# A change to a kernel

A Trainium2 kernel in raw Bass. Each change is traced through the code before it is run; then its result is given, and at the end why.

## The inputs

From the reference program:

~~~python
D_MODEL = 1024
BATCH = 1
SEQ = 256
DEPTH = 2
PLE_DIM = 256
N_HEADS = 16
HEAD_DIM = 64
ATT_DIM = N_HEADS * HEAD_DIM
NSA_KV_HEADS = 4
NSA_KV_DIM = NSA_KV_HEADS * HEAD_DIM
CMP_BLOCK = 32
CMP_STRIDE = 16
CMP_HIDDEN = 256
SEL_BLOCK = 64
SEL_TOPN = 16
WINDOW = 512
NSA_Q_BLOCK = 64
NSA_PROJ = ATT_DIM + 6 * NSA_KV_DIM + 3 * N_HEADS
MOBA_KV_HEADS = 4
MOBA_KV_DIM = MOBA_KV_HEADS * HEAD_DIM
MOBA_BLOCK = 256
MOBA_TOPK = 3
MOBA_Q_BLOCK = 16
N_GROUPS = 4
EXPERTS_PER_GROUP = 8
N_EXPERTS = N_GROUPS * EXPERTS_PER_GROUP
TOPK_IN_GROUP = 2
D_EXPERT = 128
NORM_EPS = 1e-6
FORCED_SCORE = 1e9
DEPTH_2 = 1
D_MIX = D_MODEL
D_POOL = D_MIX // 2
D_ATTN = D_MIX - D_POOL
POOL_WINDOWS = (2, 4, 8, 16)
N_POOL_GROUPS = len(POOL_WINDOWS)
POOL_GROUP_DIM = D_POOL // N_POOL_GROUPS
N_HEADS_2 = D_ATTN // HEAD_DIM
DILATION_PAIRS = ((128, 1), (512, 4), (2048, 16))
Q_BLOCK = 128
D_PROJ_IN = D_POOL + 3 * D_ATTN
D_FF = 2816
N_MOD = 9
EPS = 1e-6
_drawn_inputs = setup_inputs
def setup_inputs(seed=0):
    out = dict(first_inputs(seed))
    for name, value in second_inputs(seed + 1).items():
        if name != "x":
            out[name + "_2"] = value
    return out
def setup_inputs(seed=0):
    import zlib
    import numpy as np
    out = dict(_drawn_inputs(seed))
    spreads = {}
    factors = {'ln_ple': 2.721,
     'a_ck_pos': 4.009,
     'k_norm_shared': 3.111,
     'b_q_norm': 2.934,
     'moe_b_expert': 3.181,
     'b_ada_2': 4.014,
     'g_ffn1_2': 8.0,
     'g_mix_2': 6.733,
     'pool_scale_2': 8.0,
     'g_ffn2_2': 8.0}
    for name, (base, spread) in spreads.items():
        noise = np.random.default_rng([zlib.crc32(name.encode()), seed]).standard_normal(out[name].shape)
        drawn = base * np.exp(spread * noise) if base else spread * noise
        out[name] = jnp.asarray(drawn.astype(out[name].dtype))
    for name, factor in factors.items():
        out[name] = (out[name] * factor).astype(out[name].dtype)
    return out
~~~

## The kernel

This version passes the check below. Parts that the changes do not touch are left out, as marked.

~~~python
import collections
import math
from contextlib import ExitStack
import numpy as np
import concourse.bass as bass
from concourse import mybir
ALU = mybir.AluOpType
ACT = mybir.ActivationFunctionType
F32 = mybir.dt.float32
F32R = mybir.dt.float32r
AX = mybir.AxisListType.X
P = 128
D = 1024
TT = 2
# ... lines 15 to 25 left out
    at = 0
# ... lines 27 to 39 left out
    def up(self, name, *labels, by=1):
        self.count[name] += by
        for label in labels:
            self.value[label] = (self.handles[name], self.count[name])
        return self.handles[name]
    def restart(self):
        self.count, self.dry = {n: 0 for n in self.handles}, False
    def at(self, *label):
        if self.dry:
            return self.value.get(label, (self.handles["full"], 1))
        return self.value[label]
# ... lines 51 to 79 left out
def plan_stream(w):
# ... lines 81 to 137 left out
    chunks, loads, first = [], [], {}
# ... lines 139 to 150 left out
def program(nc, d, out, plan, first_chunk):
    with ExitStack() as ctx:
        def sb(name, shape, dt=F32):
            return ctx.enter_context(nc.sbuf_tensor(name, shape, dt))
        def ap(t, at, n, parts=P):
            return t[0:parts, at:at + n]
# ... lines 157 to 159 left out
        H = sb("H", [P, TT, D])
        XN = sb("XN", [P, TT, D])
# ... lines 162 to 165 left out
        TT_ = sb("TT", [P, 768], F32R)
        GI = sb("GI", [1, 2], mybir.dt.int32)
        AR = sb("AR", [P, 11008])
# ... lines 169 to 173 left out
        S = sb("S", [P, 640])
        iota = sb("iota", [P, 8])
        C = sb("C", [P, NCOL])
        epsc = sb("epsc", [P, 1])
# ... lines 178 to 193 left out
        names += ["x0", "x1", "gain", "cols", "kr", "ct", "pl", "br", "lm", "wp", "ag", "gf", "out00", "out01", "out10", "out11"]
        names += ["full", "whi", "wlo", "xraw", "act", "xsplit", "dve", "hnew", "hpool", "pool"]
        G = Signals({n: ctx.enter_context(nc.semaphore("s_" + n)) for n in names})
        up, at = G.up, G.at
# ... lines 198 to 202 left out
        def rs(t):
            return S[:, 6 + t:7 + t]
        def tok(t):
            return slice(128 * t, 128 * t + 128)
        def half(hf):
            return slice(512 * hf, 512 * hf + 512)
        def heads(v):
            return v.rearrange("p (h e) -> p h e", e=64)
        def two(v):
            return v.rearrange("p (a n) -> p a n", a=2)
        XNF = XN[:, :, :].rearrange("p a n -> p (a n)")
        PB = [ap(AR, 768 * i, 768) for i in range(3)]
        PT = [ap(AR, 2304 + 384 * i, 384) for i in range(4)]
        SQ = two(ap(AR, 2304, 1024))
        QN = two(ap(AR, 3840, 2048))
        KV = two(ap(AR, 5888, 3072))
        KS = [v.rearrange("p (g n) -> p g n", g=8) for v in (HT[:, :, :, :].rearrange("p a b n -> p (a b n)"), KL[:, :])]
        GT = two(S[:, 64:160])
        KB = TT_[:, 0:120].rearrange("p (g a n) -> p g a n", g=4, a=2)
        KK = [XNF[:, 1024 * i:1024 * i + 1024].rearrange("p (g n) -> p g n", g=4) for i in range(2)]
        BL = [ap(AR, 1024 * i, 1024).rearrange("p (t n) -> p t n", t=16) for i in range(2)]
        FL = ap(AR, 3328, 256)
        HR = ap(AR, 3328, 480).rearrange("p (a g n) -> p a g n", a=2, g=4)
        HTS = [two(S[:, 176 + 120 * i:296 + 120 * i]) for i in range(2)]
        CS = XNF[:, 0:480].rearrange("p (a h n) -> p a h n", a=2, h=16)
        PCT = QN[0:120, 1, 0:512]
        kc, s60 = VBK[0:60, 0, 0:64], S[0:60, 476:477]
        cm = two(S[:, 542:574])
        ss = two(S[:, 160:176])
        ss2 = two(S[:, 160:168])
        qss = two(S[:, 510:542])
        Z = two(ap(AR, 3840, 4096))
        AG = XNF[:, 0:1536].rearrange("p (g n) -> p g n", g=4)
        WP = AR[:, 10496:11008].rearrange("p (g n) -> p g n", g=4)
# ... lines 237 to 246 left out
        def p_of(m, t):
            return two(PB[m % 3][:, 0:512] if t else PB[m % 3][:, 512:768])
        def stat(m):
            s = 12 + 12 * (m % 4)
            return two(S[:, s:s + 4]), two(S[:, s + 4:s + 8]), two(S[:, s + 8:s + 12])
# ... lines 252 to 258 left out
        SG = [ap(AR, 256 * i, 256) for i in range(2)]
        HID = ap(AR, 512, 1024).rearrange("p (j a n) -> p j a n", j=2, a=2)
        ACC = [ap(AR, at_, 1024) for at_ in (9984, 9984, 1536, 2560, 1536, 2560, 1536, 9216, 2560)]
        XSH, XSL = (v[:, :].rearrange("p (t n) -> p t n", t=8) for v in (XHT, XLT))
        GAR = two(TT_[:, :])
# ... lines 264 to 267 left out
        YH, YL = KL[:, 0:1024], KL[:, 1024:2048]
        R = ap(AR, 6144, 1600)
        PL = ap(AR, 7744, 512)
        BR = AR[0:1, 6144:7168]
# ... lines 272 to 277 stand in the diff
        def rows_of(name, t, k):
            return H[:, t, k:D:8] if name == "mix0" else H[:, t, 128 * k:128 * k + 128]
        def by_group(t, hf):
            return H[:, t, half(hf)].rearrange("p (k n) -> p k n", k=4)
# ... lines 282 to 288 left out
        for name, n in (("L", 36), ("mg", 1), ("sg", 1), ("gx", 4), ("og", 4), ("g_eq", 4), ("g_t", 4), ("g_m", 1), ("sel", 32), ("x", 8),
# ... lines 290 to 292 left out
            v = two(R[:, at_:at_ + 2 * n])
# ... lines 294 to 301 left out
        for stage in ("ffn1", "ffn2"):
            for j in range(12):
                ada_due[stage, j] = [q // 4 for q in ada_quarters(stage, j - 1) if q % 4 == 3] if j else []
        POOLED = {"ffn1": (1,), "o2": (1,), "ffn2": ()}
        SHIFTED, WHOLE = ("ffn1", "mix2", "ffn2"), ("mix0", "nsa", "moba", "mixer")
        def h_labels(stage):
            return [("h", stage, t, hf) for t in range(TT) for hf in range(2)]
        def tensor_program(e):
# ... lines 310 to 328 left out
            def weights(halved=False):
                k = split_no[next_chunk()]
                e.wait_ge(*(at("wlo half", k) if halved else at("wlo", k)))
# ... lines 332 to 338 left out
                e.matmul(o, ah, bh, start=start, stop=False)
                e.matmul(o, ah, bl, start=False, stop=False)
                return e.matmul(o, al, bh, start=False, stop=stop)
# ... lines 342 to 350 stand in the diff
            def turn_half(name, t, a, stage, by):
                e.wait_ge(*at("h", stage, t, a))
                b = bank("fm", name, t, a, by=by, of=(2 * t, 2 * t + 1))
                for u in range(4):
                    ins = e.transpose(b[:, tok(u)], H[:, t, 512 * a + 128 * u:512 * a + 128 * u + 128], ID)
                ins.then_inc(up("full", ("fm", name, t, a)))
            def turn_rows(name, js, ready, of=tuple(range(8))):
                banks = [bank("fm", name, j, by=[("xs", name, 2 * j + 1)], of=of) for j in js]
                for t in range(TT):
                    e.wait_ge(*at(*ready[t]))
# ... lines 361 to 376 left out
            def narrow_rows(name, n, by, of=tuple(range(8))):
                b = bank("rows", name, by=by, of=of)
                e.wait_ge(*at("nr", name))
                for t in range(TT):
                    ins = e.matmul(b[:, n * t:n * t + n], NR[0:2 * n, tok(t)], col(f"sum{n}", 0, n)[0:2 * n, :], start=True, stop=True)
# ... lines 382 to 420 left out
            def first_products(x, pair, part, label, between=None):
                c = []
                for t in range(TT):
                    for i in range(2):
# ... lines 425 to 428 left out
                        for u in range(4):
                            e.wait_ge(*at("xs", x, t, 4 * i + u))
                            if t == 0 and u == 0:
                                e.wait_ge(*(at("wlo half", k) if i and k in halves else at("wlo", k)))
# ... lines 433 to 447 left out
            first = {}
# ... lines 449 to 532 left out
            def ada_sum(part, of=tuple(range(8))):
                e.wait_ge(*at("ada", part))
                if part % 3 == 2:
                    for hf in range(2):
                        b = bank("ada", part, hf, by=[("gate", part, hf)], of=of)
                        e.matmul(b[:, :], ones[:, :], ACC[part][:, half(hf)], start=True, stop=True).then_inc(up("full", ("adasum", part, hf)))
# ... lines 539 to 630 left out
            def experts(l, stage):
# ... lines 632 to 661 left out
                def ranks():
                    og = RV["og"]
                    b = bank("rank", l, by=[("rk", l)], of=(2,))
                    e.wait_ge(*at("first", l, "og"))
# ... lines 666 to 735 left out
                def down(s):
                    x = STEPS[s - 1][0]
                    first, last = s in (1, 8, 16), s in (7, 15, 19)
# ... lines 739 to 837 left out
            def nsa():
# ... lines 839 to 923 left out
                def ready(i):
# ... lines 925 to 932 left out
            def moba():
# ... lines 934 to 941 left out
                def ready(i):
# ... lines 943 to 948 left out
            def mixer(stage):
                def project_z(c):
                    project(("z", c), "mix2", lambda t: [("z", c, t)])
                def pool_mean(g, of):
                    b = bank("pm", g, by=[("pm", g)], of=of)
                    e.matmul(b[:, 0:256], Z[:, 0, tok(g)], AG[:, g, 0:256], start=True, stop=False)
                    e.matmul(b[:, 128:256], Z[:, 1, tok(g)], AG[:, g, 256:384], start=False, stop=True).then_inc(up("full", ("pm_full", g)))
# ... lines 956 to 964 left out
                project(("z", 3), "mix2", lambda t: [("z", 3, t)], between=lambda: turn_heads("zq", Z[:, :, 512:1024], range(8), [("z", 1, 1)]))
# ... lines 966 to 982 left out
                def ready(i):
                    turned = [("lo", "zq", 2 * i), ("lo", "zk", 2 * i)] if i % 2 == 0 else []
                    return turned + ([("tl",), ("z", 3, 1)] if i == 0 else [])
                attention("mixer", mix_pairs, keys, 4, ready, {0: pool_first, 1: pool_second, 2: pool_third}, stage="o2")
# ... lines 987 to 997 left out
            gated("ffn1", 11, ffn_view, "ffn1", "mix2")
            mixer("ffn1")
            out_project("o2", "mixer", (7,), "ffn2")
            gated("ffn2", 11, ffn_view, "ffn2")
# ... lines 1002 to 1019 left out
        def scalar_program(e):
            chunks = Ahead()
            def split(ns):
                for n in ns:
# ... lines 1024 to 1027 left out
                    e.activation(wh[:, k % WBUF, :], ring[:, n % RING, :], ACT.Copy, scale=1.0).then_inc(up("whi", ("whi", k)))
# ... lines 1029 to 1031 left out
            def split_half(n, x, b):
# ... lines 1033 to 1038 left out
                e.activation(h, r, ACT.Copy, scale=1.0).then_inc(up("whi", ("whi", k) if x else ("whi half", k)))
            def warm(name):
                e.activation(S[:, 9:10], epsc[:, 0:1], ACT.Sqrt, scale=1.0).then_inc(up("act", ("warm", name)))
            def squares(name, t, ready, halves_=(0, 1)):
                for hf in halves_:
# ... lines 1044 to 1052 stand in the diff
                    squares(name, t, lambda hf: ready(t, hf))
                roots(name)
            def roots(name):
                e.wait_ge(*at("ms", name))
                e.activation(S[:, 4:6], S[:, 4:6], ACT.Sqrt, scale=1.0 / D, bias=epsc[:, 0:1]).then_inc(up("act", ("rms", name)))
            def high_all(name, gain, groups):
                for i in groups:
                    if i % 2 == 0:
                        e.wait_ge(*at("fm", name, i // 2))
                    e.activation(XH[:, i, :], ps("fm", name, i // 2)[:, 256 * (i % 2):256 * (i % 2) + 256], ACT.Copy,
                                 scale=gain[:, i:i + 1]).then_inc(up("xraw", ("xh", name, i)))
            def router_high(name, n, c):
                e.wait_ge(*at("land", c))
                e.activation(router(n, 0), ring[:, c % RING, 0:8 * n].rearrange("p (t n) -> p t n", t=8), ACT.Copy, scale=1.0).then_inc(up("act", ("rwh", name)))
            def narrow_out(name, n):
                e.wait_ge(*at("narrow", name))
                e.activation(NR[0:2 * n, :], ps("narrow", name)[0:2 * n, 0:256], ACT.Copy, scale=1.0).then_inc(up("act", ("nr", name)))
            def turned(name, t, i):
                if i % 4 == 0:
                    e.wait_ge(*at("fm", name, t, i // 4))
                return ps("fm", name, t, i // 4)[:, tok(i % 4)]
            def high_rows(name, t, gain, groups=range(8)):
                for i in groups:
                    src = turned(name, t, i)
                    e.activation(XH[:, i, tok(t)], src, ACT.Copy, scale=gain[:, i:i + 1]).then_inc(up("xraw", ("xh", name, t, i)))
            def shifted_rows(name, t, gain, bias, groups):
                for i in groups:
                    src = turned(name, t, i)
# ... lines 1081 to 1094 stand in the diff
                shifted_rows(name, 0, gain, bias, range(4))
            def end(name, stage, gain, bias):
                n, b = *chunks.due(AHEAD), 1 if name == "mix2" else 2
# ... lines 1098 to 1105 stand in the diff
                for j, n in by_pairs(heads):
                    e.wait_ge(*at("th", name, j))
                    for u in range(2):
                        r = slice(64 * u, 64 * u + 64)
                        src = ps("th", name, j)[r, 0:256 * n].rearrange("p (a n) -> p a n", a=n)
                        for p in (0, 64) if both else (64 * u,):
                            ins = e.activation(dst(j + u, n)[p:p + 64], src, ACT.Copy, scale=gain if isinstance(gain, float) else gain[r, :])
                    ins.then_inc(up("act", ("hi", name, j)))
            def root(v, *ready):
                e.wait_ge(*at(*ready))
                return e.activation(v, v, ACT.Sqrt, scale=1.0 / 64, bias=epsc[0:v.shape[0], 0:1])
            def attention(name, pairs, jo, hooks={}, splits=()):
                n = len(pairs)
                for i in range(n + 3):
                    if i < n:
# ... lines 1121 to 1123 left out
                        for t in (1, 0):
                            o, w = p_of(i, t), 256 if t else 128
                            src = two(ps("s", name, i, t)[:, 0:2 * w])
                            e.wait_ge(*at("mn", name, i, t))
                            for u in range(2):
                                ins = e.activation(o[:, u, :], src[:, u, :], ACT.Exp, scale=1.0, bias=mn[:, t, u:u + 1], accum_out=sm[:, t, u:u + 1])
# ... lines 1130 to 1132 left out
                    if 2 <= i < n + 2:
                        m = i - 2
                        for u in range(2):
# ... lines 1136 to 1138 left out
                            e.activation(PT[2 * (m % 2) + u], ps("tu", name, m, u)[:, 0:384], ACT.Copy, scale=1.0).then_inc(up("act", ("pt", name, m, u)))
                    if i >= 3:
                        if (i - 2) % BRANCHES[name] == 0:
                            j = pairs[i - 3][0][0] // 2
                            e.wait_ge(*at("o", name, j))
                            e.activation(XH[:, jo + j, :], ps("o", name, j)[:, 0:256], ACT.Copy, scale=1.0).then_inc(up("xraw", ("xh", name, j)))
                    if i in splits:
                        take()
            def ada_sums(stage, j):
                for part in ada_due[stage, j]:
                    if part % 3 == 2:
                        for hf in range(2):
                            e.wait_ge(*at("adasum", part, hf))
                            e.activation(GTB[:, part // 3 % 2, half(hf)], ps("ada", part, hf)[:, :], ACT.Copy,
                                         scale=1.0 if part == 5 else 0.5).then_inc(up("act", ("gate", part, hf)))
            def gated(name, n, l):
# ... lines 1155 to 1160 left out
                def turn_hidden(j):
# ... lines 1162 to 1164 left out
                    e.activation(HT[:, j % 2, 0, :], ps("tn", name, j)[:, :], ACT.Copy, scale=1.0).then_inc(up("act", ("hth", name, j)))
# ... lines 1166 to 1179 left out
            def moe(l, stage):
                def high_part(t, hf):
                    e.wait_ge(*at("h", stage, t, hf))
                    e.activation(HH[:, t, 4 * hf:4 * hf + 4, :], by_group(t, hf), ACT.Copy, scale=1.0).then_inc(up("act", ("hh", l, t, hf)))
# ... lines 1184 to 1203 left out
            def experts(l):
                name = f"moe{l}"
                gain = col(f"ffn{l}", 0, 8)
                def turn_hidden(s):
# ... lines 1208 to 1211 left out
                    e.activation(HT[:, s % 2, 0, 0:n], ps("tn", name, s)[:, 0:n], ACT.Copy, scale=1.0).then_inc(up("act", ("hth", name, s)))
# ... lines 1213 to 1226 left out
                def y_high(x):
                    for hf in range(2):
# ... lines 1229 to 1231 left out
                        e.activation(YH[:, half(hf)], ps("yx", l, x, hf)[:, :], ACT.Copy, scale=1.0).then_inc(up("act", ("yh", l, x, hf)))
# ... lines 1233 to 1239 left out
                e.wait_ge(*at("rs", name))
                for t in range(TT):
                    e.wait_ge(*at("gu", name, 0, t))
                    e.activation(SG[t], ps("gu", name, 0, t)[:, 0:256], ACT.Silu, scale=rs(t)).then_inc(up("act", ("sg", name, 0, t)))
                for k in range(8):
                    e.wait_ge(*at("gax", l, k))
                    e.activation(XSH[:, k, :], ps("ga", l, k)[:, 0:384], ACT.Copy, scale=gain[:, k:k + 1]).then_inc(up("xraw", ("xh3", l, k)))
# ... lines 1247 to 1266 left out
            def ple(l, stage):
# ... lines 1268 to 1276 left out
                for hf in range(2):
# ... lines 1278 to 1282 left out
                    for t in range(TT):
# ... lines 1284 to 1290 left out
                        if hf == 0:
                            e.wait_ge(*at("rs", f"ple{l}"))
                        e.wait_ge(*at("pj", (f"ple{l}", hf), t))
                        e.activation(XN[:, t, half(hf)], ps("pj", (f"ple{l}", hf), t)[:, :], ACT.Sigmoid, scale=rs(t)).then_inc(up("act", ("sig", l, t, hf)))
            def nsa():
# ... lines 1296 to 1308 left out
                e.wait_ge(*at("rs", "mix0"))
                for t in range(TT):
                    e.wait_ge(*at("pj", "kv0", t))
                    e.activation(KV[:, t, half(0)], ps("pj", "kv0", t)[:, :], ACT.Copy, scale=rs(t)).then_inc(up("act", ("kv", 0, t)))
                e.wait_ge(*at("rows", "mix0"))
                gv = ps("rows", "mix0")[:, 0:96].rearrange("p (a n) -> p a n", a=2)
                for t in range(TT):
                    e.activation(GT[:, t, :], gv[:, t, :], ACT.Sigmoid, scale=rs(t)).then_inc(up("act", ("gt", t)))
                e.wait_ge(*at("cols"))
                e.activation(SC8, col("c", 0, 8), ACT.Silu, scale=1.0).then_inc(up("act", ("silu_c",)))
                def kv_part(c):
                    take(2)
                    for t in range(TT):
                        b = ps("pj", f"kv{c}", t)
                        e.wait_ge(*at("pj", f"kv{c}", t))
                        e.activation(KV[:, t, half(c)], b[:, :], ACT.Copy, scale=rs(t)).then_inc(up("act", ("kv", c, t)))
                        e.activation(SQ[:, t, 256 * c - 256:256 * c], b[:, 0:256], ACT.Square, scale=rs(t)).then_inc(up("act", ("kvsq", c, t)))
                def q_part(c):
                    for t in range(TT):
                        b = ps("pj", f"q{c}", t)
                        e.wait_ge(*at("pj", f"q{c}", t))
                        e.activation(QN[:, t, half(c)], b[:, :], ACT.Copy, scale=rs(t)).then_inc(up("act", ("q", c, t)))
                        if c:
                            e.wait_ge(*at("qss", 0, t))
                        e.activation(SQ[:, t, :], b[:, :], ACT.Square, scale=rs(t)).then_inc(up("act", ("qsq", c, t)))
# ... lines 1334 to 1345 left out
                root(S[:, 160:176], "kvss", 2, 1).then_inc(up("act", ("kvroot",)))
                def first_layer(i):
                    e.wait_ge(*at("fl halves", i))
                    e.activation(FL, ps("fl", i)[:, 0:256], ACT.Copy, scale=1.0).then_inc(up("act", ("fl copy", i)))
# ... lines 1350 to 1355 left out
                e.activation(HTS[0], two(ps("fl", 0)[:, 256:384])[:, :, 0:60], ACT.Gelu_apprx_tanh, scale=1.0).then_inc(up("act", ("gelu", 0)))
# ... lines 1357 to 1359 left out
                e.activation(kc, ps("kc")[0:60, 0:64], ACT.Copy, scale=1.0).then_inc(up("act", ("kcraw",)))
                e.activation(VBK[0:60, 0, 64:128], ps("kc")[0:60, 0:64], ACT.Square, scale=1.0, accum_out=s60).then_inc(up("act", ("kcsq",)))
                e.wait_ge(*at("kcsq"))
                e.activation(s60, s60, ACT.Sqrt, scale=1.0 / 64, bias=epsc[0:60, 0:1]).then_inc(up("act", ("kcroot",)))
# ... lines 1364 to 1384 left out
            def moba(stage):
# ... lines 1386 to 1399 left out
                e.wait_ge(*at("rs", "kv"))
                for t in range(TT):
                    e.wait_ge(*at("pj", "skv", t))
                    e.activation(KV[:, t, 0:512], ps("pj", "skv", t)[:, :], ACT.Copy, scale=rs(t)).then_inc(up("act", ("skv", t)))
                    e.activation(SQ[:, t, 0:256], ps("pj", "skv", t)[:, 0:256], ACT.Square, scale=rs(t)).then_inc(up("act", ("skvsq", t)))
                root(S[:, 160:168], "skvss", 1).then_inc(up("act", ("skvroot",)))
                for c in range(2):
                    if c == 0:
                        take(2)
                    for t in range(TT):
# ... lines 1410 to 1413 left out
                        e.activation(QN[:, t, half(c)], b[:, :], ACT.Copy, scale=rs(t)).then_inc(up("act", ("bq", c, t)))
                        e.wait_ge(*(at("bqss", 0, t) if c else at("skvss", t)))
                        e.activation(SQ[:, t, :], b[:, :], ACT.Square, scale=rs(t)).then_inc(up("act", ("bqsq", c, t)))
                    if c == 0:
# ... lines 1418 to 1420 left out
                        high(("bt", 0), range(8), every_other, S[:, 8:9])
                root(qss[:, :, 8:16], "bqss", 1, 1).then_inc(up("act", ("broot", 1)))
                def late_heads(*js):
                    high(("bt", 1), js, lambda j, n: every_other(8 + j, n), S[:, 8:9])
                attention("moba", moba_pairs, 0, {1: lambda: late_heads(0, 1, 2, 3), 2: lambda: late_heads(4, 5), 3: lambda: late_heads(6, 7)}, (4, 6))
            def mixer(stage):
                begin("mix2", stage, MT[:, 24:32], MT[:, 16:24], [("mod", 3), ("mod", 4)])
                end("mix2", stage, MT[:, 24:32], MT[:, 16:24])
                def z_part(c):
                    if c != 3:
                        take(2)
                    if c == 2:
                        e.wait_ge(*at("xs", "mix2", 1, 7))
                    for t in range(TT):
                        e.wait_ge(*at("pj", ("z", c), t))
                        e.activation(Z[:, t, half(c)], ps("pj", ("z", c), t)[:, :], ACT.Copy, scale=0.125 if c == 1 else 1.0).then_inc(up("act", ("z", c, t)))
                def pool_mean(g):
# ... lines 1438 to 1440 left out
                    e.activation(pooled(g), ps("pm", g)[:, 0:256], ACT.Copy, scale=1.0).then_inc(up("act", ("pm", g)))
                def pool_mix(g):
                    e.wait_ge(*at("px_full", g))
                    e.activation(pooled(g), ps("px", g)[:, 0:256], ACT.Copy, scale=col("pool", g)).then_inc(up("act", ("px", g)))
# ... lines 1445 to 1473 left out
            end("ffn1", "ple1", MT[:, 8:16], MT[:, 0:8])
            gated("ffn1", 11, "ffn1")
            mixer("ffn1")
            take(3)
            begin("ffn2", "o2", MT[:, 40:48], MT[:, 32:40], [("mod", 6), ("mod", 7)])
            end("ffn2", "o2", MT[:, 40:48], MT[:, 32:40])
# ... lines 1480 to 1487 stand in the diff
                for n in ns:
                    k = split_no[n]
                    h = wh[:, k % WBUF, :]
# ... lines 1491 to 1507 left out
            def mean_of_all(name):
                for t in range(TT):
                    e.wait_ge(*at("sq", name, 1, t))
                e.tensor_tensor(S[:, 4:6], S[:, 0:2], S[:, 2:4], ALU.add).then_inc(up("dve", ("ms", name)))
            def inverse_root_of_all(name):
                e.wait_ge(*at("rms", name))
                e.reciprocal(S[:, 6:8], S[:, 4:6]).then_inc(up("dve", ("rs", name)))
# ... lines 1515 to 1529 stand in the diff
                    e.scalar_tensor_tensor(out=XL[:, i, :], in0=ps("fm", name, i // 2)[:, 256 * (i % 2):256 * (i % 2) + 256], scalar=gain[:, i:i + 1],
                                           in1=XH[:, i, :].bitcast(F32), op0=ALU.mult, op1=ALU.subtract).then_inc(up("xsplit", ("xs", name, i)))
            def router_low(name, n, c):
                e.wait_ge(*at("rwh", name))
                e.tensor_tensor(router(n, 1), ring[:, c % RING, 0:8 * n].rearrange("p (t n) -> p t n", t=8), router(n, 0).bitcast(F32), ALU.subtract).then_inc(up("dve", ("rwl", name), ("raw", c)))
            def rows(name, t, groups, free=()):
                for label in free:
                    e.wait_ge(*at(*label))
                for i in groups[::2]:
                    x, h, lo = (v[:, i:i + 2, tok(t)] for v in (XF, XH, XL))
# ... lines 1540 to 1543 left out
            def low_rows(name, t, gain, groups=range(8)):
                for i in groups:
                    if i % 4 == 0:
                        e.wait_ge(*at("xh", name, t, i + 3))
                    e.scalar_tensor_tensor(out=XL[:, i, tok(t)], in0=ps("fm", name, t, i // 4)[:, tok(i % 4)], scalar=gain[:, i:i + 1],
                                           in1=XH[:, i, tok(t)].bitcast(F32), op0=ALU.mult, op1=ALU.subtract).then_inc(up("xsplit", ("xs", name, t, i)))
            def split_half(n, x, b):
# ... lines 1551 to 1553 left out
                    halves.add(k)
                e.wait_ge(*at("whi", k) if x else at("whi half", k))
                e.tensor_tensor(lo, r, h.bitcast(F32), ALU.subtract).then_inc(up("wlo", ("wlo", k) if x else ("wlo half", k)))
            def shifted(name):
# ... lines 1558 to 1566 stand in the diff
                e.wait_ge(*at(*ready))
                if gate is None:
                    e.tensor_tensor(dst, b[:, :], dst, ALU.add).then_inc(up("hnew", ("h", stage, t, hf), ("hps", stage, t, hf)))
                    return
                for part in parts:
                    e.wait_ge(*at("gate", part, hf))
                e.tensor_tensor(tmp, b[:, :], gate[:, half(hf)], ALU.mult).then_inc(up("dve", ("hps", stage, t, hf)))
# ... lines 1574 to 1579 left out
                e.tensor_tensor(HL[:, t, c, :], by_group(t, hf), HH[:, t, c, :].bitcast(F32), ALU.subtract).then_inc(up("dve", ("hl", l, t, hf)))
            def out_project(stage, gate=None, parts=(), sums=(), following=None, gathered=None):
                for hf in range(2):
                    take()
# ... lines 1584 to 1590 stand in the diff
                            low_part(gathered, 0, 0)
                            low_part(gathered, 1, 0)
                            low_all(name, col(f"ffn{gathered}", 0, 8), range(4))
                            router_low(name, 36, routers[gathered])
                        if gathered is not None and hf and t:
                            take()
                        add_to_h(stage, t, hf, ps("pj", (stage, hf), t), ("pj", (stage, hf), t), gate, parts)
                    for part in sums if hf == 0 else ():
                        ada_turned(part)
            def sum_up(stage, n, gate, parts, following):
# ... lines 1601 to 1607 stand in the diff
            def low(name, heads, part, high_part, gain, both=False):
                for j, n in by_pairs(heads):
                    e.wait_ge(*at("hi", name, j))
# ... lines 1611 to 1621 left out
            def inverse(v, *ready):
                e.wait_ge(*at(*ready))
# ... lines 1624 to 1626 left out
            def q_norm(name, root, c):
# ... lines 1628 to 1630 left out
                for t in range(TT):
                    ins = spread(heads(QN[:, t, half(c)]), v[:, t, :], 8)
                ins.then_inc(up("dve", (name, c)))
            def attention(name, pairs, jo, gated=False, hooks={}, splits=(), behind_first=None):
# ... lines 1635 to 1653 left out
                for i in range(n + 3):
# ... lines 1655 to 1657 left out
                    if i < n:
                        mn = stat(i)[0]
                        for t in (1, 0):
                            w = 256 if t else 128
                            e.wait_ge(*at("s", name, i, t))
                            e.tensor_reduce(mn[:, t, :], two(ps("s", name, i, t)[:, 0:2 * w]), AX, ALU.max, negate=True).then_inc(up("dve", ("mn", name, i, t)))
# ... lines 1664 to 1712 left out
            def first_of(l, x, mx, n, names, ready):
                eq, t1, mn, oh = (RV[k] for k in names)
                e.wait_ge(*at(*ready))
# ... lines 1716 to 1722 left out
                e.tensor_tensor(oh, t1, mn.unsqueeze(2).broadcast_to([P, 2, n]), ALU.is_equal).then_inc(up("dve", ("first", l, names[3])))
            def tiles(l):
# ... lines 1725 to 1735 left out
                e.wait_ge(*at(*then(e.tensor_tensor(w, two(rk[:, 0:8]), off.unsqueeze(1).broadcast_to([P, 2, 4]), ALU.add), "place", l)))
# ... lines 1737 to 1751 left out
            def route(l):
# ... lines 1753 to 1761 left out
                e.wait_ge(*at("rs", f"moe{l}"))
# ... lines 1763 to 1772 left out
                e.wait_ge(*at("first", l, "og"))
# ... lines 1774 to 1782 left out
                e.wait_ge(*at("first", l, "o1"))
# ... lines 1784 to 1797 left out
                e.wait_ge(*at(*then(e.tensor_tensor(cb, cb, wide(S[:, 6:8], 8), ALU.mult), "cbs", l)))
# ... lines 1799 to 1843 left out
            def experts(l):
# ... lines 1845 to 1861 left out
                def y_low(x):
                    for hf in range(2):
                        e.wait_ge(*at("yh", l, x, hf))
                        e.tensor_tensor(YL[:, half(hf)], ps("yx", l, x, hf)[:, :], YH[:, half(hf)].bitcast(F32), ALU.subtract).then_inc(up("dve", ("yl", l, x, hf)))
                def own_rows():
# ... lines 1867 to 1869 left out
                    e.wait_ge(*at(*then(e.tensor_copy(hi, two(PL)), "plhi", l)))
                    e.tensor_tensor(lo, two(PL), hi.bitcast(F32), ALU.subtract).then_inc(up("dve", ("plsplit", l)))
# ... lines 1872 to 1909 left out
            def ple(l):
                name = f"ple{l}"
                gain, first_half, second_half = col(name, 0, 8), range(4), range(4, 8)
                def gate_rows(t, hf):
                    tmp, dst = XN[:, t, half(hf)], H[:, t, half(hf)]
# ... lines 1915 to 1925 left out
                rms(name)
# ... lines 1927 to 1929 left out
                gate_rows(1, 0)
                take()
                if l:
# ... lines 1933 to 1939 stand in the diff
                else:
                    take(1, 1)
                    gate_rows(0, 1)
# ... lines 1943 to 1948 left out
            def nsa():
# ... lines 1950 to 1957 left out
                rms("mix0")
# ... lines 1959 to 1979 left out
                e.tensor_copy(KR[:, 0:280], AR[:, 128:408]).then_inc(up("dve", ("fixed",)))
# ... lines 1981 to 1989 left out
                inverse(S[:, 160:176], "kvroot").then_inc(up("dve", ("kvinv",)))
# ... lines 1991 to 1994 left out
                e.tensor_scalar(S[:, 8:9], col("aq"), 0.125, None, ALU.mult).then_inc(up("dve", ("g8", "aq")))
# ... lines 1996 to 2006 left out
                low(("qt", 0), range(8), every_other, every_other, S[:, 8:9])
                def gelu():
                    x, u = two(ps("fl", 1)[:, 256:384])[:, :, 0:60], HTS[0]
# ... lines 2010 to 2015 left out
                    e.wait_ge(*at(*then(e.tensor_scalar(u, u, 0.5, 0.5, ALU.mult, ALU.add), "half")))
# ... lines 2017 to 2084 left out
            def moba():
# ... lines 2086 to 2089 left out
                rms("kv")
# ... lines 2091 to 2094 left out
                inverse(S[:, 160:168], "skvroot").then_inc(up("dve", ("skvinv",)))
# ... lines 2096 to 2098 left out
                e.tensor_scalar(S[:, 8:9], col("bq"), 0.125, None, ALU.mult).then_inc(up("dve", ("g8", "bq")))
                for c in range(2):
# ... lines 2101 to 2105 left out
                    if c == 0:
                        q_norm("bn", "broot", 0)
                        low("skt", range(4), lambda j, n: KS[1][:, j:4:2, :], lambda j, n: KS[0][:, j:4:2, :], col("ks"), True)
                        low(("bt", 0), range(8), every_other, every_other, S[:, 8:9])
                def late_heads(*js):
                    low(("bt", 1), js, lambda j, n: every_other(8 + j, n), lambda j, n: every_other(8 + j, n), S[:, 8:9])
# ... lines 2112 to 2114 left out
            def mixer():
                shifted("mix2")
# ... lines 2117 to 2139 left out
            e.tensor_copy(IDR[:, :], AR[:, 512:640]).then_inc(up("dve", ("ident",)))
            e.tensor_tensor(ID2[:, :], AR[:, 512:576], AR[:, 576:640], ALU.add).then_inc(up("dve", ("ident2",)))
            e.wait_ge(*at("tri"))
            e.tensor_copy(MK[:, :], AR[:, 0:128])
# ... lines 2144 to 2153 left out
            shifted("ffn1")
            gated("ffn1", 11, "ffn1")
            sum_up("ffn1", 11, GTB[:, 0, :], [2], "mix2")
            mixer()
            out_project("o2", GTB[:, 1, :], [5], (7,), "ffn2")
            shifted("ffn2")
            gated("ffn2", 11, "ffn2")
            sum_up("ffn2", 11, GTB[:, 0, :], [8], "end")
# ... lines 2162 to 2172 stand in the diff
                e.wait_ge(*at("hps", stage, 1, hf))
                e.tensor_tensor(dst, dst, XN[:, 1, half(hf)], ALU.add).then_inc(up("hpool", ("h", stage, 1, hf)))
            def wait_h(stage):
# ... lines 2176 to 2185 left out
            e.memset(AR[:, 512:640], 0.0)
            e.memset(ones[:, :], 1.0)
            e.memset(epsc[:, :], EPS).then_inc(up("pool", ("zeros",)))
            e.wait_ge(*at("zeros"))
            e.affine_select(out=AR[:, 512:640], in_=AR[:, 512:640], compare_op=ALU.not_equal, fill=1.0, base=0, pattern=[[-1, P]],
# ... lines 2191 to 2194 left out
            e.memset(AR[:, 0:128], 0.0).then_inc(up("pool", ("zeros2",)))
            e.wait_ge(*at("zeros2"))
            e.affine_select(out=AR[:, 0:128], in_=AR[:, 0:128], compare_op=ALU.is_ge, fill=FAR, base=0, pattern=[[-1, P]],
                            channel_multiplier=1).then_inc(up("pool", ("tri",)))
            e.dma_start(AR[:, 128:408], d["kr"]).then_inc(up("kr", ("kr",), by=16), 16)
# ... lines 2200 to 2213 left out
            for hf in range(2):
                add_to_h("ffn1", hf)
            e.wait_ge(*at("fm", "mix2", 1, 1))
            e.dma_start(XNF[:, 0:1536], d["ag"]).then_inc(up("ag", ("ag",), by=16), 16)
            for hf in range(2):
                add_to_h("o2", hf)
            wait_h("o2")
            bias_row(8)
            e.dma_start(GF, d["g_final_2"].unsqueeze(0).broadcast_to([P, D])).then_inc(up("gf", ("gf",), by=16), 16)
            add_bias(8)
        def sync_program(e):
            for t in range(TT):
                e.dma_start(H[:, t, :], d["x"][0, tok(t), :]).then_inc(up(f"x{t}", ("x", t), by=16), 16)
            group = {}
            for n, (_, width, chunk, of_group) in enumerate(plan):
                if n >= RING:
# ... lines 2230 to 2241 left out
                e.dma_start(ring[:, n % RING, 0:width], src).then_inc(up(f"w{n % NSEM}", ("land", n), by=16), 16)
                if n == 2:
                    e.dma_start(C[:, 8:NCOL], d["cols"][:, 8:NCOL]).then_inc(up("cols", ("cols",), by=16), 16)
# ... lines 2245 to 2251 stand in the diff
        programs = (tensor_program, scalar_program, vector_program, gpsimd_program, sync_program)
        for count in programs:
            count(Counting())
# ... lines 2255 to 2278 left out
    mult = (dist >= 0) * ((dist <= 128) * 1.0 + (dist % 4 == 0) + (dist % 16 == 0))
# ... lines 2280 to 2297 left out
    before = np.triu(np.ones((P, P), np.float32), 1)
# ... lines 2299 to 2301 left out
def pack(inp, cst):
# ... lines 2303 to 2306 left out
    def two(v):
        return np.tile(np.reshape(v, (64, 1)), (2, 1))
    def w2(v):
        return np.transpose(np.reshape(v, (2, P, 64)), (1, 0, 2)).reshape(P, 128)
    parts = {"mix0": f8(inp["ln_mix"][0]), "mix1": blocks(inp["ln_mix"][1]), "kv": blocks(inp["kv_norm"]),
             "ffn0": blocks(inp["ln_ffn"][0]), "ffn1": blocks(inp["ln_ffn"][1]), "ple0": blocks(inp["ln_ple"][0]), "ple1": blocks(inp["ln_ple"][1]),
             "g1": f8(inp["g_ffn1_2"]), "g2": f8(inp["g_mix_2"]), "g3": f8(inp["g_ffn2_2"]), "c": f8(inp["c_2"]),
             "aq": two(inp["a_q_norm"]), "ak0": two(inp["a_k_norm"][0, 0]), "ak1": two(inp["a_k_norm"][0, 1]),
             "ak2": two(inp["a_k_norm"][0, 2]), "ks": two(inp["k_norm_shared"]), "bq": two(inp["b_q_norm"]),
# ... lines 2316 to 2347 left out
~~~

## The check

Each version is built for the chip and then run in the instruction-level simulator with its race detector on. The run must end, and the outputs must be finite and agree with the reference within bounds. A version can fail by a data race, a semaphore race, a deadlock, NaN or inf, wrong values, a read of memory that it has not written, or a refusal by the build. The simulator fills memory that was never written with NaN and refuses most reads of bytes that still belong to an earlier tile.

## Change 1, to the kernel above

~~~diff
--- before.py
+++ after.py
@@ -272,6 +272,7 @@
         GTB = two(ap(AR, 7168, 2048))
         GF = ap(AR, 9216, 1024)
         SC8 = S[:, 576:584]
+        HG, OUT = ap(AR, 3840, 1024), ap(AR, 4864, 1024)
         MT = S[:, 584:632]
         def router(n, part):
             return TT_[:, 0:16 * n].rearrange("p (t a n) -> p t a n", t=8, a=2)[:, :, part, :]
@@ -342,9 +343,9 @@
             def x_of(k, t):
                 return XH[:, k, tok(t)], XL[:, k, tok(t)]
             def feature_major(name, t, by, of=tuple(range(8))):
-                e.wait_ge(*at("scaled", name, t))
                 for a in range(2):
                     b = bank("fm", name, t, a, by=by(a), of=of)
+                    e.wait_ge(*at("scaled", name, t, a))
                     for u in range(4):
                         ins = e.transpose(b[:, tok(u)], XN[:, t, 4 * a + u:D:8], ID)
                     ins.then_inc(up("full", ("fm", name, t, a)))
@@ -1044,9 +1045,15 @@
                     e.wait_ge(*at(*ready(hf)))
                     e.activation(XN[:, t, half(hf)], H[:, t, half(hf)], ACT.Square, scale=1.0,
                                  accum_out=S[:, t + 2 * hf:t + 2 * hf + 1]).then_inc(up("act", ("sq", name, t, hf)))
-            def root_of(name, t):
-                e.wait_ge(*at("ms", name, t))
-                e.activation(S[:, 4 + t:5 + t], S[:, 4 + t:5 + t], ACT.Sqrt, scale=1.0 / D, bias=epsc[:, 0:1]).then_inc(up("act", ("rms", name, t)))
+            def squares_and_root(name, t, ready, halves_):
+                if 0 in halves_:
+                    squares(name, t, ready, (0,))
+                e.wait_ge(*at("sq", name, t, 0))
+                e.activation(S[:, 10 + t:11 + t], S[:, t:t + 1], ACT.Identity, scale=1.0 / D, bias=epsc[:, 0:1]).then_inc(up("act", ("first", name, t)))
+                squares(name, t, ready, (1,))
+                e.wait_ge(*at("first", name, t))
+                e.wait_ge(*at("sq", name, t, 1))
+                e.activation(S[:, 4 + t:5 + t], S[:, t + 2:t + 3], ACT.Sqrt, scale=1.0 / D, bias=S[:, 10 + t:11 + t]).then_inc(up("act", ("rms", name, t)))
             def rms(name, ready):
                 warm(name)
                 for t in range(TT):
@@ -1081,14 +1088,15 @@
                     e.activation(XF[:, i, tok(t)], src, ACT.Identity, scale=gain[:, i:i + 1], bias=bias[:, i:i + 1]).then_inc(up("xraw", ("xf", name, t, i)))
             def scaled(name, t):
                 e.wait_ge(*at("rs", name, t))
-                e.activation(XN[:, t, :], H[:, t, :], ACT.Copy, scale=rs(t)).then_inc(up("act", ("scaled", name, t)))
+                for a in range(2):
+                    x, h = (v[:, t, :].rearrange("p (n e) -> p n e", e=8)[:, :, 4 * a:4 * a + 4] for v in (XN, H))
+                    e.activation(x, h, ACT.Copy, scale=rs(t)).then_inc(up("act", ("scaled", name, t, a)))
             def begin(name, stage, gain, bias, free):
                 warm(name)
                 if name == "ffn2":
                     for t in range(TT):
                         squares(name, t, lambda hf: ("h", stage, t, hf), (0,))
-                squares(name, 0, lambda hf: ("h", stage, 0, hf), (0, 1) if name == "mix2" else (1,))
-                root_of(name, 0)
+                squares_and_root(name, 0, lambda hf: ("h", stage, 0, hf), (0, 1) if name == "mix2" else (1,))
                 scaled(name, 0)
                 for label in free:
                     e.wait_ge(*at(*label))
@@ -1098,8 +1106,7 @@
                 split_half(n, 0, b)
                 shifted_rows(name, 0, gain, bias, range(4, 8))
                 split_half(n, 1, b)
-                squares(name, 1, lambda hf: ("h", stage, 1, hf), (0, 1) if name == "mix2" else (1,))
-                root_of(name, 1)
+                squares_and_root(name, 1, lambda hf: ("h", stage, 1, hf), (0, 1) if name == "mix2" else (1,))
                 scaled(name, 1)
                 shifted_rows(name, 1, gain, bias, range(8))
             def high(name, heads, dst, gain, both=False):
@@ -1480,8 +1487,9 @@
             gated("ffn2", 11, "ffn2")
             warm("end")
             for t in range(TT):
-                squares("end", t, lambda hf: ("h", "ffn2", t, hf))
-                root_of("end", t)
+                squares_and_root("end", t, lambda hf: ("h", "ffn2", t, hf), (0, 1))
+            e.wait_ge(*at("rs", "end", 1))
+            e.activation(OUT[:, 512:1024], HG[:, 512:1024], ACT.Copy, scale=rs(1)).then_inc(up("act", ("final", 1, 1)))
         def vector_program(e):
             chunks, pieces = Ahead(), {"n": 0}
             def split(ns):
@@ -1515,15 +1523,9 @@
             def rms(name):
                 mean_of_all(name)
                 inverse_root_of_all(name)
-            def mean(name, t):
-                e.wait_ge(*at("sq", name, t, 1))
-                e.tensor_tensor(S[:, 4 + t:5 + t], S[:, t:t + 1], S[:, t + 2:t + 3], ALU.add).then_inc(up("dve", ("ms", name, t)))
             def inverse_root(name, t):
                 e.wait_ge(*at("rms", name, t))
                 e.reciprocal(rs(t), S[:, 4 + t:5 + t]).then_inc(up("dve", ("rs", name, t)))
-            def norm(name, t):
-                mean(name, t)
-                inverse_root(name, t)
             def low_all(name, gain, groups):
                 for i in groups:
                     e.wait_ge(*at("xh", name, i | 1))
@@ -1558,9 +1560,8 @@
                 n, b = chunks.one()[0], 1 if name == "mix2" else 2
                 split_half(n, 0, b)
                 rows(name, 0, range(4, 8))
-                mean(name, 1)
+                inverse_root(name, 1)
                 split_half(n, 1, b)
-                inverse_root(name, 1)
                 rows(name, 1, range(8))
             def add_to_h(stage, t, hf, b, ready, gate=None, parts=()):
                 dst, tmp = H[:, t, half(hf)], XN[:, t, half(hf)]
@@ -1584,7 +1585,7 @@
                     take(1, 1 if following and hf else AHEAD)
                     for t in range(TT):
                         if following and hf and t:
-                            norm(following, 0)
+                            inverse_root(following, 0)
                             rows(following, 0, range(4))
                         if gathered is not None and hf and t == 0:
                             name = f"moe{gathered}"
@@ -1601,7 +1602,7 @@
                 for t in range(TT):
                     for hf in range(2):
                         if t and hf == 0:
-                            norm(following, 0)
+                            inverse_root(following, 0)
                         elif t and following != "end":
                             rows(following, 0, range(4))
                         add_to_h(stage, t, hf, ps("y", stage, t, hf), ("y", stage, n - 1, t, hf), gate, parts)
@@ -1933,7 +1934,7 @@
                     ada_pieces(4)
                     take(1, 1)
                     gate_rows(0, 1)
-                    norm("ffn1", 0)
+                    inverse_root("ffn1", 0)
                     ada_turned(1)
                     rows("ffn1", 0, range(4))
                     gate_rows(1, 1)
@@ -2162,11 +2163,18 @@
             e.wait_ge(*at("gf"))
             for t in range(TT):
                 if t:
-                    norm("end", 1)
+                    for hf in range(2):
+                        ins = e.tensor_tensor(HG[:, half(hf)], H[:, t, half(hf)], GF[:, half(hf)], ALU.mult)
+                    ins.then_inc(up("dve", ("hg",)))
+                    inverse_root("end", 1)
                 e.wait_ge(*at("rs", "end", t))
-                for hf in range(2):
-                    e.scalar_tensor_tensor(out=XN[:, t, half(hf)], in0=H[:, t, half(hf)], scalar=rs(t), in1=GF[:, half(hf)], op0=ALU.mult,
-                                           op1=ALU.mult).then_inc(up("dve", ("final", t, hf)))
+                if t == 0:
+                    for hf in range(2):
+                        e.scalar_tensor_tensor(out=XN[:, t, half(hf)], in0=H[:, t, half(hf)], scalar=rs(t), in1=GF[:, half(hf)], op0=ALU.mult,
+                                               op1=ALU.mult).then_inc(up("dve", ("final", t, hf)))
+                else:
+                    e.wait_ge(*at("hg"))
+                    e.tensor_scalar(OUT[:, 0:512], HG[:, 0:512], rs(t), None, ALU.mult).then_inc(up("dve", ("final", t, 0)))
         def gpsimd_program(e):
             def add_to_h(stage, hf):
                 dst = H[:, 1, half(hf)]
@@ -2245,7 +2253,7 @@
             for t in range(TT):
                 for hf in range(2):
                     e.wait_ge(*at("final", t, hf))
-                    e.dma_start(out[0, tok(t), half(hf)], XN[:, t, half(hf)]).then_inc(up(f"out{t}{hf}", ("out", t, hf), by=16), 16)
+                    e.dma_start(out[0, tok(t), half(hf)], OUT[:, half(hf)] if t else XN[:, t, half(hf)]).then_inc(up(f"out{t}{hf}", ("out", t, hf), by=16), 16)
             for t in range(TT):
                 for hf in range(2):
                     e.wait_ge(*at("out", t, hf))
~~~

### Trace

1. The hunks in order.
 - Names HG = AR[3840:4864] and OUT = AR[4864:5888].
 - `feature_major` waits per half on ("scaled", name, t, a), after the bank is taken.
 - ACT: `root_of` becomes `squares_and_root`, with new scratch S[:, 10+t] and label ("first", name, t).
 - `scaled` is written as two strided halves of XN.
 - `begin` and `end` call the new root.
 - The ACT tail computes the roots for "end", then writes OUT[:, 512:1024] and increments for ("final", 1, 1).
 - DVE: `mean` and `norm` go; `inverse_root` stands alone in `shifted`, `out_project`, `sum_up` and `ple`.
 - DVE tail: H[:, 1] * GF goes to HG, then OUT[:, 0:512] is written.
 - Sync stores OUT for t = 1.

2. Space and aliasing of HG/OUT. No allocation is added. AR[3840:5888] is also QN and the lower half of Z (3840..7936). In ffn2 the users whose place is printed are SG 0..512, HID 512..1536, ACC at 2560, BR at 6144..7168, GTB 7168..9216 and GF 9216..10240. None of these meets 3840..5888. Z is last used in the mixer, whose results feed o2 and thus everything in ffn2. The alias closes there as far as the lines are printed.

3. Can the tensor engine read the wrong columns after the split of `scaled`? For a = 0 the view writes columns 8n+0..3, for a = 1 columns 8n+4..7. The transposes read `XN[:, t, 4 * a + u:D:8]`, u = 0..3. With a = 1, u = 3 that is column 7, 15, ..., inside the second half. Each half's wait names its own label. Taking the bank first only moves a wait on older bank readers ahead of it. The squares written to XN come from ACT itself and precede the `rs` wait, which follows them through `rms`.

4. Is the arithmetic of the root the same? Identity gives S[:, t]/1024 + eps in S[:, 10+t]. Sqrt takes S[:, t+2]/1024 plus that bias. The sum is mean + eps. Both biases are [P,1] pointers, and the Trainium skill's ScalarE page allows a pointer bias. The Sqrt has waits for ("first", name, t) and ("sq", name, t, 1), so both of its same-engine inputs are covered; Identity has ("sq", name, t, 0).

5. Does S[:, 10:12] collide? `warm` writes S[:, 9:10], the gain is S[:, 8:9], `rs` is 6..7, and `stat(0)` starts at 12. No printed line uses 10 or 11. Labels ("first", l, "og") have an integer second part, so ("first", "ffn1", 0) differs. For ffn1 the half-0 squares lie in lines left out; the old mean consumed their sums, so they exist, and their label cannot be read here.

6. S[:, 4+t] is now written only by ACT. Its previous reader is the DVE reciprocal of the preceding norm. ACT waits for that reciprocal's `rs` before its earlier scaled copy or gated work, so write-after-read is ordered. S[:, t] and S[:, t+2] no longer have a DVE reader in these stages. rs(t) is rewritten after ("rms", name, t), an ACT count later than the preceding scaled copy on the same FIFO. These close.

7. Removed waits. `mean` held `e.wait_ge(*at("sq", name, t, 1))` on DVE. For t = 1 of "end" that wait implied, through ACT's squares, that ("h", "ffn2", 1, 0) and ("h", "ffn2", 1, 1) had completed, before any DVE read of H[:, 1]. Its replacement, the wait in `inverse_root("end", 1)` on ("rms", "end", 1), also implies it. Where does the new H read sit relative to that wait?

8. DVE order at the end of `sum_up("ffn2", ..., "end")`:
 - t = 0: add_to_h(0, 0), add_to_h(0, 1).
 - t = 1, hf = 0: inverse_root("end", 0), then add_to_h(1, 0).
 - t = 1, hf = 1: the `elif` is false for "end", then add_to_h(1, 1). POOLED["ffn2"] is (), so DVE writes H[:, 1] itself; the lines of that last add are left out, while the label consumed is ("h", "ffn2", 1, hf).
 - Tail: wait "gf", a DMA issued by gpsimd after `wait_h("o2")`, unrelated to ffn2's H.
 - t = 0: wait ("rs", "end", 0), whose increment preceded both t = 1 adds. Two STT finals on H[:, 0].
 - t = 1: `e.tensor_tensor(HG[:, half(hf)], H[:, t, half(hf)], GF[:, half(hf)], ALU.mult)` for hf = 0, 1, then `inverse_root("end", 1)`.
 So no printed wait between the final add into H[:, 1, 512:1024] and the HG read names that add or anything after it.

9. Does the in-order DVE queue cover this? The VectorE page of the Trainium skill says the DRAIN does not make a same-engine read-after-write safe and that a semaphore is wanted. It also reports that one intervening DVE op removed the stale read in its measurement, and here the two finals intervene. Those finals carry increments for sync, but DVE never waits on them, so no synchronisation edge arises. The kernel's own style treats such pairs as needing a wait: `at("hg")` before OUT, ("rs", "end", t) straight after its own reciprocal, `zeros` on gpsimd. The half-0 part of H may be covered by a wait inside add_to_h(1, 1) on its product; the half-1 add has nothing later before it is read.

10. Remaining tail. ACT waits ("rs", "end", 1); that reciprocal follows the HG multiplies on DVE, the same counter counts `hg` first, and ACT's read of HG[:, 512:1024] follows. DVE waits `hg` before OUT[:, 0:512]. Sync waits ("final", 1, 0) on dve and ("final", 1, 1) on act, and stores matching halves of OUT. XN[:, 0] for t = 0 is overwritten by DVE only after ("rms", "end", 0), past both squares. There is no cycle: ACT's wait on rs end 1 comes after its own rms for t = 1.

11. Weighing. Values are algebraically right, space holds and nothing deadlocks. The one open place is the HG multiply of H[:, 1, 512:1024], moved ahead of the waits that covered the last ffn2 add on the same engine. With the race detector on, an unordered write and read of H is the expected first failure, on every schedule. The doubt is whether two intervening instructions or a left-out wait cover it. The forecast is a data race.

Verdict before the run: it fails with a data race (chance of passing: 17 in 100).

### Result

The version failed with a data race.

~~~text
RaceCondition: Single-core race (core 0)
READ(H) without proper synchronization with prior op WRITE(H) which is DVE instruction #1280, but this READ is only synchronized with DVE instructions through #1279.
Prior Instruction I-5521 : DVE TensorTensor wait:S[s_dve]>=690 out=[dt.float32@H_set+1536:[[2048, 128], [1, 512]]] in=[dt.float32@H_set+1536:[[2048, 128], [1, 512]], dt.float32@XN_set+1536:[[2048, 128], [1, 512]]] op=AluOpType.add  update:S[s_hnew]++1
Current Instruction I-5527 : DVE TensorTensor out=[dt.float32@AR_set+4352:[[11008, 128], [1, 512]]] in=[dt.float32@H_set+1536:[[2048, 128], [1, 512]], dt.float32@AR_set+9728:[[11008, 128], [1, 512]]] op=AluOpType.mult  update:S[s_dve]++1
~~~

## Trying a fix

Steps 8 and 9 found this: DVE #1280 (I-5521) is the last ffn2 add into H[:, 1, 512:1024], signalled on s_hnew; I-5527 is the half-1 HG multiply, synchronised only through #1279. It needs a wait on that add's own label.

~~~diff
--- before.py
+++ after.py
@@ -2165,4 +2165,5 @@
                 if t:
                     for hf in range(2):
+                        e.wait_ge(*at("h", "ffn2", t, hf))
                         ins = e.tensor_tensor(HG[:, half(hf)], H[:, t, half(hf)], GF[:, half(hf)], ALU.mult)
                     ins.then_inc(up("dve", ("hg",)))
~~~

Each multiply now waits for the s_hnew count of the add that wrote its half of H. Both adds stand earlier in the same DVE program, so the wait cannot close a cycle, and no count or space changes. The later HG and OUT accesses already wait on hg or the second reciprocal. What remains is a hidden fault in the tail, such as a left-out user of AR[3840:5888]; that seems unlikely. Chance of passing: 90 in 100.

The patched version passed the check.

The run confirms that the added waits are enough for the check; the patched version was not run on a chip. The patch cures the fault and keeps the whole change. The half-0 wait was not tested alone; the message's "through #1279" suggests that its add was already covered. The forecast's "OUT accesses already wait on hg or the second reciprocal" misses the stores, which wait on `at("final", t, hf)`. Its "It needs a wait on that add's own label" is stricter than the rule: a wait that reaches the add through a later increment, such as the one on `("rms", "end", 1)` in step 7, also orders the read. That the half-0 add signals on `s_hnew` too rests on left-out lines of `add_to_h`.

## Why change 1 failed

A DVE read of bytes that an earlier DVE instruction wrote needs a wait that reaches the write, or an explicit drain. That such a read is not safe by itself comes from the race detector's message and from the VectorE page of the Trainium skill, on DRAIN. Before the change, `norm("end", 1)` and its `at("sq", name, t, 1)` stood ahead of these reads. The page's measurement, with one intervening DVE op, makes chip harm unlikely but not excluded.

The trace in hindsight. Steps 7 to 9 decided it, with the right pair and cause. Step 9's "here the two finals intervene" is incomplete, and step 11's count, "two intervening instructions", is false. For the half-1 read there are three: two `scalar_tensor_tensor` finals and the half-0 multiply. Step 8 rested on left-out lines of `add_to_h`; the message settles that the last add increments `s_hnew`, and that intervening instructions do not satisfy the race detector.

Step 5's doubt about the ffn1 half-0 label is answered by the run: outside the dry count `at` returns `self.value[label]`, which needs the label to exist, and the version was built and ran as far as the final norm. Step 6's "S[:, 4+t] is now written only by ACT" is false as a general statement: `mean_of_all` still writes S[:, 4:6] on DVE. It holds only for the stages that use `squares_and_root`, and the reported race does not involve it. Step 10's reading of the remaining tail is borne out by the patched version, which passed.

To carry over. When a DVE read is moved ahead of a cross-engine wait, check whether that wait was also what ordered an earlier DVE write of the same bytes; other DVE instructions in between do not count as a wait for the race detector.
